# A change to a kernel

A Trainium2 kernel in Tile. Each change is traced through the code before it is run; then its result is given, and at the end why.

## The inputs

From the reference program:

~~~python
D_MODEL = 1024
BATCH = 1
SEQ = 256
DEPTH = 1
POOL_WIDTH = D_MODEL // 2
POOL_WINDOWS = (2, 4, 8, 16)
N_POOL_GROUPS = len(POOL_WINDOWS)
POOL_GROUP = POOL_WIDTH // N_POOL_GROUPS
N_HEADS = 8
HEAD_DIM = 64
ATTN_WIDTH = N_HEADS * HEAD_DIM
MOBA_BLOCK = 256
MOBA_TOPK = 3
Q_CHUNK = 32
D_FF = 4 * D_MODEL
N_BRANCHES = 2
IN_WIDTH = POOL_WIDTH + 3 * ATTN_WIDTH + N_BRANCHES * D_MODEL
EPS = 1e-6
NEG = -1e30
kernel_name = "hybrid_pool_moba_gated_block"
_drawn_inputs = setup_inputs
def setup_inputs(seed: int = 0) -> dict:
    key = jax.random.key(seed)
    ks = jax.random.split(key, 16)
    f32 = jnp.float32
    def nrm(k, shape, fan_in):
        return jax.random.normal(k, shape, f32) * (fan_in ** -0.5)
    def gain(k, shape):
        return 1.0 + 0.02 * jax.random.normal(k, shape, f32)
    L = DEPTH
    return {
        "x": jax.random.normal(ks[0], (BATCH, SEQ, D_MODEL), f32),
        "norm_mix_pre": gain(ks[1], (L, D_MODEL)),
        "w_in": nrm(ks[2], (L, D_MODEL, IN_WIDTH), D_MODEL),
        "b_gate": 0.01 * jax.random.normal(ks[3], (L, N_BRANCHES * D_MODEL), f32),
        "pool_w": nrm(ks[4], (L, N_POOL_GROUPS, POOL_GROUP, POOL_GROUP), POOL_GROUP),
        "pool_scale": gain(ks[5], (L, POOL_WIDTH)),
        "w_branch_pool": nrm(ks[6], (L, POOL_WIDTH, D_MODEL), POOL_WIDTH),
        "w_branch_attn": nrm(ks[7], (L, ATTN_WIDTH, D_MODEL), ATTN_WIDTH),
        "w_out": nrm(ks[8], (L, D_MODEL, D_MODEL), D_MODEL),
        "norm_mix_post": gain(ks[9], (L, D_MODEL)),
        "norm_mlp_pre": gain(ks[10], (L, D_MODEL)),
        "w_up": nrm(ks[11], (L, D_MODEL, D_FF), D_MODEL),
        "w_down": nrm(ks[12], (L, D_FF, D_MODEL), D_FF),
        "norm_mlp_post": gain(ks[13], (L, D_MODEL)),
    }
def setup_inputs(seed=0):
    import zlib
    import numpy as np
    out = dict(_drawn_inputs(seed))
    spreads = {}
    factors = {'norm_mix_pre': 3.095,
     'b_gate': 23.742,
     'pool_scale': 10.784,
     'norm_mix_post': 10.387,
     'norm_mlp_pre': 44.023,
     'norm_mlp_post': 54.194}
    for name, (base, spread) in spreads.items():
        noise = np.random.default_rng([zlib.crc32(name.encode()), seed]).standard_normal(out[name].shape)
        drawn = base * np.exp(spread * noise) if base else spread * noise
        out[name] = __import__('jax').numpy.asarray(drawn.astype(out[name].dtype))
    for name, factor in factors.items():
        out[name] = (out[name] * factor).astype(out[name].dtype)
    return out
~~~

## The kernel

This version passes the check below.

~~~python
from contextlib import ExitStack
import concourse.bass as bass
import concourse.tile as tile
from concourse import mybir
from concourse.masks import make_identity
from concourse._compat import with_exitstack
F32 = mybir.dt.float32
F32R = mybir.dt.float32r
BF16 = mybir.dt.bfloat16
AF = mybir.ActivationFunctionType
ALU = mybir.AluOpType
AX = mybir.AxisListType
ENG = mybir.EngineType
P = 128
D = 1024
S = 256
NT = S // P
KD = D // P
H = 8
DH = 64
PW = 512
AW = 512
NG = 4
DFF = 4096
EPS = 1e-6
QSCALE = DH ** -0.5
MASKED = -1e33
@with_exitstack
def hybrid_block(ctx: ExitStack, tc: tile.TileContext, x, norm_mix_pre, w_in, b_gate, pool_w, pool_scale,
                 w_branch_pool, w_branch_attn, w_out, norm_mix_post, norm_mlp_pre, w_up, w_down,
                 norm_mlp_post, out):
    nc = tc.nc
    ctx.enter_context(tc.manual_schedule(engines={ENG.PE, ENG.Activation, ENG.DVE, ENG.SP, ENG.Pool}))
    const = ctx.enter_context(tc.tile_pool(name="const", bufs=1))
    act = ctx.enter_context(tc.tile_pool(name="act", bufs=1))
    wraw = ctx.enter_context(tc.tile_pool(name="wraw", bufs=3))
    wspl = ctx.enter_context(tc.tile_pool(name="wspl", bufs=4))
    junk = ctx.enter_context(tc.tile_pool(name="junk", bufs=1))
    small = ctx.enter_context(tc.tile_pool(name="small", bufs=2))
    psum = ctx.enter_context(tc.tile_pool(name="psum", bufs=8, space=bass.MemoryType.PSUM))
    def bank(name):
        return psum.tile([P, 512], F32, tag="bank", name=name)
    mix = ExitStack()
    mixer = mix.enter_context(tc.tile_pool(name="mixer", bufs=1))
    fill = nc.const_aps.tensor(1.0, [P, P], BF16)
    busy = bank("busy")
    def keep_busy(n):
        for _ in range(n):
            nc.tensor.matmul(busy[:, 0:P], fill, fill, start=True, stop=True)
    keep_busy(26)
    eps = const.tile([P, 1], F32, name="eps")
    nc.vector.memset(eps, EPS)
    warm = const.tile([P, 1], F32, name="warm")
    nc.scalar.activation(warm, eps, AF.Sqrt)
    ident = const.tile([P, P], F32, name="ident")
    make_identity(nc, ident)
    class Block:
        def __init__(self, w, k0, nk, c0, n, name, by=None):
            self.w, self.k0, self.nk, self.c0, self.n, self.name, self.by = w, k0, nk, c0, n, name, by or nk
        def load(self, k=0):
            if k == 0:
                self.raw = wraw.tile([P, self.nk, self.n], F32, tag="raw", name=self.name + "_r")
            r0 = (self.k0 + k) * P
            nc.sync.dma_start(self.raw[:, k:k + self.by, :], self.w[
                r0:r0 + self.by * P, self.c0:self.c0 + self.n].rearrange("(k p) c -> p k c", p=P))
        def allot(self):
            self.hi = wspl.tile([P, self.nk, self.n], F32R, tag="hi", name=self.name + "_h")
            self.lo = wspl.tile([P, self.nk, self.n], F32R, tag="lo", name=self.name + "_l")
        def split_hi(self, k=0, eng=None):
            s = slice(k, k + self.by)
            if eng:
                eng.tensor_copy(self.hi[:, s, :], self.raw[:, s, :])
            else:
                nc.scalar.activation(self.hi[:, s, :], self.raw[:, s, :], AF.Copy)
        def split_lo(self, eng, k=0, c=slice(None)):
            s = slice(k, k + self.by)
            eng.tensor_tensor(self.lo[:, s, c], self.raw[:, s, c], self.hi[:, s, c].bitcast(F32), ALU.subtract)
        def split(self, shared):
            self.allot()
            for k in range(0, self.nk, self.by):
                self.split_piece(k, shared)
        def split_piece(self, k, shared, hi=None):
            cut = self.n * 11 // 16
            self.split_hi(k, hi)
            if shared:
                self.split_lo(nc.vector, k, slice(0, cut))
                self.split_lo(nc.gpsimd, k, slice(cut, self.n))
            else:
                self.split_lo(nc.vector, k)
        def load_all(self):
            for k in range(0, self.nk, self.by):
                self.load(k)
    NCH = DFF // 512
    order = []
    def group(w, c0, n, rows, name, by=None):
        nk = 2048 // n
        g = [Block(w, k0, nk, c0, n, f"{name}_{k0}", by) for k0 in range(rows.start, rows.stop, nk)]
        order.extend(g)
        return g
    all_k = range(0, KD)
    bv = [Block(w_in[0], k0, 4, PW + 2 * AW, 512, f"v_{k0}", by=1) for k0 in (0, 4)]
    bq = group(w_in[0], PW, 512, all_k, "q", by=2)
    bk = group(w_in[0], PW + AW, 512, all_k, "k")
    bp = group(w_in[0], 0, 512, all_k, "p")
    bg = [group(w_in[0], PW + 3 * AW + 512 * i, 512, all_k, f"g{i}") for i in range(4)]
    bb = [group(w[0], c * 512, 512, range(0, 4), f"b{n}{c}")
          for c in range(2) for n, w in (("p", w_branch_pool), ("a", w_branch_attn))]
    bo = group(w_out[0], 0, D, all_k, "o")
    bu, bd = [None] * NCH, [None] * NCH
    for j in (0, 1):
        bu[j] = group(w_up[0], j * 512, 512, all_k, f"up{j}")
    for j in range(NCH):
        bd[j] = group(w_down[0], 0, D, range(4 * j, 4 * j + 4), f"dn{j}")
        if j + 2 < NCH:
            bu[j + 2] = group(w_up[0], (j + 2) * 512, 512, all_k, f"up{j + 2}")
    done = [0, 0]
    shared = [b for g in bb + [bq, bo, bu[0], bu[1]] for b in g]
    def load_next():
        if done[0] < len(order):
            order[done[0]].load_all()
            done[0] += 1
    def next_block():
        done[1] += 1
        return order[done[1] - 1]
    def split_next(n=1):
        for _ in range(n):
            if done[1] < len(order):
                b = next_block()
                b.split(b in shared)
                load_next()
    x_sb = act.tile([P, NT, D], F32, name="x_sb")
    def load_x(t, n):
        c = slice(n * 512, (n + 1) * 512)
        nc.sync.dma_start(x_sb[:, t, c], x[0, t * P:(t + 1) * P, c])
    class Columns:
        def __init__(self, name, parts, tag):
            self.name, self.parts = name, parts
            self.n = sum(n for _, n in parts)
            self.row = mixer.tile([self.n, P], F32, tag=tag, name=name + "_row")
            self.col = const.tile([P, self.n], F32, name=name + "_col")
        def load(self):
            at = 0
            for src, n in self.parts:
                nc.sync.dma_start(self.row[at:at + n, :], src[0].rearrange("(k p) -> k p", p=P))
                at += n
        def turn(self):
            ps = bank(self.name + "_ps")
            nc.tensor.transpose(ps[:, 0:self.n], self.row, ident[0:self.n, 0:self.n])
            nc.vector.tensor_copy(self.col, ps[:, 0:self.n])
        def __getitem__(self, k):
            return self.col[:, k:k + 1]
    g_mix = Columns("g_mix", [(norm_mix_pre, KD)], "oTh")
    others = Columns("others", [(norm_mlp_pre, KD), (pool_scale, NG), (b_gate, 16)], "oTl")
    G_MLP, P_SCALE, B_GATE = 0, KD, KD + NG
    load_x(0, 0)
    load_x(0, 1)
    g_mix.load()
    crossed = [0, 4, 1, 5, 2, 6, 3, 7]
    for k in crossed:
        bv[k // 4].load(k % 4)
    load_x(1, 0)
    load_x(1, 1)
    load_next()
    others.load()
    dist = const.tile([P, 384], F32, name="dist")
    nc.gpsimd.iota(dist[:, 0:256], pattern=[[1, 256]], base=-P, channel_multiplier=-1,
                   allow_small_or_imprecise_dtypes=True)
    nc.gpsimd.iota(dist[:, 256:384], pattern=[[1, P]], base=0, channel_multiplier=-1,
                   allow_small_or_imprecise_dtypes=True)
    nc.gpsimd.affine_select(out=dist[:, 0:256], in_=dist[:, 0:256], compare_op=ALU.is_ge, fill=MASKED,
                            base=P, pattern=[[-1, 256]], channel_multiplier=1)
    nc.gpsimd.affine_select(out=dist[:, 256:384], in_=dist[:, 256:384], compare_op=ALU.is_ge, fill=MASKED,
                            base=0, pattern=[[-1, P]], channel_multiplier=1)
    def mm3(ps, whl, rhl, start, stop):
        (wh, wl), (rh, rl) = whl, rhl
        nc.tensor.matmul(ps, wh, rh, start=start, stop=False, skip_group_check=True)
        nc.tensor.matmul(ps, wh, rl, start=False, stop=False, skip_group_check=True)
        nc.tensor.matmul(ps, wl, rh, start=False, stop=stop, skip_group_check=True)
    def mm3_wide(pss, xhl, whl, start, stop):
        (xh, xl), (wh, wl) = xhl, whl
        for n, ps in enumerate(pss):
            c = slice(n * 512, (n + 1) * 512)
            nc.tensor.matmul(ps, xh, wh[:, c], start=start, stop=False, skip_group_check=True)
            nc.tensor.matmul(ps, xh, wl[:, c], start=False, stop=False, skip_group_check=True)
        for n, ps in enumerate(pss):
            c = slice(n * 512, (n + 1) * 512)
            nc.tensor.matmul(ps, xl, wh[:, c], start=False, stop=stop, skip_group_check=True)
    def tokens(hl, k, t):
        c = slice(t * P, (t + 1) * P)
        return hl[0][:, k, c], hl[1][:, k, c]
    def wide(blocks, k):
        b = blocks[k // 2]
        return b.hi[:, k % 2, :], b.lo[:, k % 2, :]
    def narrow(blocks, k, c=slice(0, 512)):
        b = blocks[k // 4]
        return b.hi[:, k % 4, c], b.lo[:, k % 4, c]
    def two(ps):
        return ps.rearrange("p (n s) -> p n s", n=2)
    def halves():
        return [(n, slice(n * 512, (n + 1) * 512)) for n in range(2)]
    def sumsq_act(src, ss, scale=1.0):
        o = junk.tile([P, 512], BF16, name="scr_a")[:, 0:src.shape[1]]
        nc.scalar.activation(o, src, AF.Square, scale=scale, accum_out=ss)
    def sumsq_dve(src, ss):
        o = junk.tile([P, 512], BF16, name="scr_v")[:, 0:src.shape[1]]
        nc.vector.scalar_tensor_tensor(o, src, 1.0, src, op0=ALU.mult, op1=ALU.mult, accum_out=ss)
    def sumsq(src, ss):
        sumsq_act(src[:, 0:512], ss[:, 0:1])
        sumsq_act(src[:, 512:768], ss[:, 1:2])
        sumsq_dve(src[:, 768:D], ss[:, 2:3])
    def rstd(ss, rr):
        m = small.tile([P, 1], F32, name="m")
        nc.vector.tensor_scalar(m, ss[:, 0:1], ss[:, 1:2], ss[:, 2:3], op0=ALU.add, op1=ALU.add)
        yield
        sq = small.tile([P, 1], F32, name="sq")
        nc.scalar.activation(sq, m, AF.Sqrt, bias=eps, scale=1.0 / D)
        v = small.tile([P, 1], F32, name="v")
        nc.vector.tensor_scalar(v, m, -0.5 / D, -0.5 * EPS, op0=ALU.mult, op1=ALU.add)
        yield
        r = small.tile([P, 1], F32, name="r")
        nc.vector.reciprocal(r, sq)
        a = small.tile([P, 1], F32, name="nwt")
        nc.vector.scalar_tensor_tensor(a, r, r, v, op0=ALU.mult, op1=ALU.mult)
        nc.vector.scalar_tensor_tensor(rr, a, 1.5, r, op0=ALU.add, op1=ALU.mult)
        yield
    def run(chain):
        for _ in chain:
            pass
    def turn(src, k4, name):
        ps = bank(name)
        for j in range(4):
            nc.tensor.transpose(ps[:, j * P:(j + 1) * P], src[:, (4 * k4 + j) * P:(4 * k4 + j + 1) * P], ident)
        return ps
    def scaled_parts(hl, k, t, ps, gain):
        c = slice(t * P, (t + 1) * P)
        v = ps[:, (k % 4) * P:(k % 4 + 1) * P]
        hi, lo = hl[0][:, k, c], hl[1][:, k, c]
        nc.scalar.activation(hi, v, AF.Copy, scale=gain)
        nc.vector.scalar_tensor_tensor(lo, v, gain, hi.bitcast(F32), op0=ALU.mult, op1=ALU.subtract)
    def turned_parts(hl, t, ps, g):
        for k in crossed:
            scaled_parts(hl, k, t, ps[k // 4], g(k))
    def parts(hi, lo, v):
        nc.scalar.activation(hi, v, AF.Copy)
        nc.vector.tensor_tensor(lo, v, hi.bitcast(F32), ALU.subtract)
    v_sb = mixer.tile([P, NT, AW], F32, name="v_sb")
    xs = act.tile([P, NT, D], F32, tag="xs", name="xs")
    u = tuple(act.tile([P, KD, S], F32R, tag=f"uT_{i}", name=f"u{i}") for i in "hl")
    v_sb = mixer.tile([P, NT, AW], F32, name="v_sb")
    u = tuple(act.tile([P, KD, S], F32R, tag=f"uT_{i}", name=f"u{i}") for i in "hl")
    rr = [const.tile([P, 1], F32, name=f"rr{t}") for t in range(NT)]
    def norm_x(t):
        ss = small.tile([P, 3], F32, name="ss")
        sumsq(x_sb[:, t, :], ss)
        yield
        yield from rstd(ss, rr[t])
    def turn_x(t):
        return [turn(x_sb[:, t, :], k4, f"x_ps{t}{k4}") for k4 in range(2)]
    def u_parts(k, t, ps):
        scaled_parts(u, k, t, ps[k // 4], g_mix[k])
    vps = [bank(f"v_ps{t}") for t in range(NT)]
    def v_rows(t, k, first, last):
        mm3(vps[t], tokens(u, k, t), narrow(bv, k), first, last)
    V, G = nc.vector, nc.gpsimd
    for b in bv:
        b.allot()
    xT = [turn(x_sb[:, 0, :], 0, "x_ps00")]
    g_mix.turn()
    xT.append(turn(x_sb[:, 0, :], 1, "x_ps01"))
    keep_busy(14)
    x1T = []
    for i, k in enumerate(crossed):
        u_parts(k, 0, xT)
        bv[k // 4].split_piece(k % 4, True)
        if i == 4:
            load_next()
        if i == KD - 1:
            x1T.append(turn(x_sb[:, 1, :], 0, "x_ps10"))
        v_rows(0, k, i == 0, i == KD - 1)
    load_next()
    x1T.append(turn(x_sb[:, 1, :], 1, "x_ps11"))
    for i, k in enumerate(crossed):
        u_parts(k, 1, x1T)
        v_rows(1, k, i == 0, i == KD - 1)
        if i == 3:
            for b in bq:
                b.allot()
            bq[0].split_piece(0, True)
    done[1] += 2
    bq[0].split_piece(2, True, nc.vector)
    bq[1].split_piece(0, True)
    bq[1].split_piece(2, True, nc.vector)
    load_next()
    load_next()
    others.turn()
    pw = const.tile([P, NG, P], F32, name="pw")
    nc.sync.dma_start(pw, pool_w[0].rearrange("g c d -> c g d"))
    spread = mixer.tile([P, S], F32, tag="pt0", name="spread")
    rrow = const.tile([P, S], F32, name="rrow")
    def norms_x():
        chains = [norm_x(t) for t in range(NT)]
        for c in chains:
            next(c)
        bk[0].allot()
        bk[0].split_hi()
        for _ in range(3):
            for c in chains:
                next(c)
        for t in range(NT):
            nc.vector.tensor_scalar(spread[:, t * P:(t + 1) * P], ident, 0.0, rr[t], op0=ALU.mult, op1=ALU.add)
        bk[0].split_lo(nc.vector)
        done[1] += 1
        load_next()
    def evac_v():
        for t in range(NT):
            nc.scalar.activation(v_sb[:, t, :], vps[t], AF.Copy, scale=rr[t])
    def turn_factors():
        rps = bank("rr_ps")
        for t in range(NT):
            nc.tensor.transpose(rps[:, t * P:(t + 1) * P], spread[:, t * P:(t + 1) * P], ident)
        nc.vector.tensor_copy(rrow, rps[:, 0:S])
    def by_token(dst, ps):
        nc.vector.tensor_tensor(dst, two(ps), rrow[:, None, :].to_broadcast([P, 2, S]), ALU.mult)
    prob = mixer.tile([P, H, 384], F32, tag="prob", name="prob")
    def fill_slopes(heads, eng):
        for h in heads:
            eng.tensor_scalar(prob[:, h, :], dist, 2.0 ** (-8.0 * (h + 1) / H), None, op0=ALU.mult)
    def features(blocks, f2, evac, name, ahead=2):
        ps = bank(f"{name}_ps{f2}")
        for j in range(2):
            c = slice((2 * f2 + j) * P, (2 * f2 + j + 1) * P)
            for k in range(KD):
                mm3(ps[:, j * S:(j + 1) * S], narrow(blocks, k, c), (u[0][:, k, :], u[1][:, k, :]), k == 0, k == KD - 1)
        if f2 == 0:
            split_next(ahead)
        evac(2 * f2, ps)
    stacked = mixer.tile([P, 2 * H, S], F32R, tag="sg", name="stacked")
    q2, k2 = stacked[:, 0:H, :], stacked[:, H:2 * H, :]
    ql = mixer.tile([P, 4, S], F32R, tag="q_yh", name="ql")
    own = [slice(i * DH, (i + 1) * DH) for i in range(2)]
    def evac_q(f, ps):
        v = two(ps)
        for i in range(2):
            hs = slice(2 * f + i, 2 * f + i + 3, 2)
            r, other = own[i], own[1 - i]
            nc.scalar.activation(q2[r, hs, :], v[r], AF.Copy, scale=QSCALE)
            nc.gpsimd.dma_start(q2[other, hs, :], q2[r, hs, :])
            nc.vector.scalar_tensor_tensor(ql[r, f:f + 2, :], v[r], QSCALE, q2[r, hs, :].bitcast(F32),
                                           op0=ALU.mult, op1=ALU.subtract)
    def evac_k(f, ps):
        v = mixer.tile([P, 2, S], F32, tag=f"pt{1 + f // 2}", name=f"k{f}")
        by_token(v, ps)
        for i in range(2):
            hs = slice(2 * f + i, 2 * f + i + 3, 2)
            r, other = own[i], own[1 - i]
            nc.scalar.activation(k2[r, hs, :], v[r], AF.Copy)
            nc.vector.tensor_tensor(k2[other, hs, :], v[r], k2[r, hs, :].bitcast(F32), ALU.subtract)
    norms_x()
    fill_slopes(range(4), nc.gpsimd)
    features(bq, 0, evac_q, "q", 1)
    evac_v()
    features(bq, 1, evac_q, "q")
    turn_factors()
    fill_slopes(range(4, H), nc.gpsimd)
    features(bk, 0, evac_k, "k")
    features(bk, 1, evac_k, "k")
    nmax = mixer.tile([P, H, 2], F32, name="nmax")
    ssum = mixer.tile([P, 2, H], F32, name="ssum")
    rsum = mixer.tile([P, 2, H], F32, name="rsum")
    spans = ((1, 0, 256), (0, 256, 384))
    def scores(hp):
        pss = [bank(f"s_ps{2 * hp + i}") for i in range(2)]
        for i in range(2):
            h, r = 2 * hp + i, own[i]
            for t in (1, 0):
                c, o = slice(t * P, (t + 1) * P), pss[i][:, (1 - t) * S:(2 - t) * S]
                nc.tensor.matmul(o, q2[:, h, c], k2[:, h, :], start=True, stop=False, skip_group_check=True)
                nc.tensor.matmul(o, ql[r, hp, c], k2[r, h, :], start=False, stop=True, skip_group_check=True)
        for i in range(2):
            h = 2 * hp + i
            for t, a, b in spans:
                nc.vector.scalar_tensor_tensor(prob[:, h, a:b], pss[i][:, a:b], rr[t], prob[:, h, a:b],
                                               op0=ALU.mult, op1=ALU.add)
        hs = slice(2 * hp, 2 * hp + 2)
        for t, a, b in spans:
            nc.vector.tensor_reduce(nmax[:, hs, t], prob[:, hs, a:b], axis=AX.X, op=ALU.max, negate=True)
        for h in range(2 * hp, 2 * hp + 2):
            for t, a, b in spans:
                nc.scalar.activation(prob[:, h, a:b], prob[:, h, a:b], AF.Exp, bias=nmax[:, h, t:t + 1],
                                     accum_out=ssum[:, t, h:h + 1])
    pTs = {}
    def turn_probs(hp):
        for h in range(2 * hp, 2 * hp + 2):
            pp = bank(f"t_ps{h}")
            nc.tensor.transpose(pp[:, 0:P], prob[:, h, 256:384], ident)
            nc.tensor.transpose(pp[:, P:2 * P], prob[:, h, 0:P], ident)
            nc.tensor.transpose(pp[:, 2 * P:3 * P], prob[:, h, P:2 * P], ident)
            pTs[h] = mixer.tile([P, 384], F32, tag="pT", name=f"pT{h}", bufs=4)
            nc.scalar.activation(pTs[h], pp[:, 0:384], AF.Copy)
    def attend(po, hp):
        for h in range(2 * hp, 2 * hp + 2):
            c = slice(h * DH, (h + 1) * DH)
            nc.tensor.matmul(po[0][:, c], pTs[h][:, 0:P], v_sb[:, 0, c], start=True, stop=True, skip_group_check=True)
            nc.tensor.matmul(po[1][:, c], pTs[h][:, P:2 * P], v_sb[:, 0, c], start=True, stop=False,
                             skip_group_check=True)
            nc.tensor.matmul(po[1][:, c], pTs[h][:, 2 * P:3 * P], v_sb[:, 1, c], start=False, stop=True,
                             skip_group_check=True)
    o_sb = mixer.tile([P, NT, AW], F32, name="o_sb")
    oT = tuple(mixer.tile([P, 4, S], F32R, tag=f"oT{i}", name=f"oT{i}") for i in "hl")
    def attended(po):
        nc.vector.reciprocal(rsum, ssum)
        for t in range(NT):
            nc.vector.tensor_tensor(o_sb[:, t, :].rearrange("p (h d) -> p h d", h=H),
                                    po[t].rearrange("p (h d) -> p h d", h=H),
                                    rsum[:, t, :, None].to_broadcast([P, H, DH]), ALU.mult)
    def turn_attended():
        for t in range(NT):
            c = slice(t * P, (t + 1) * P)
            ps = turn(o_sb[:, t, :], 0, f"ot_ps{t}")
            parts(oT[0][:, :, c], oT[1][:, :, c], ps.rearrange("p (f s) -> p f s", f=4))
    PAD = 16
    pt = [mixer.tile([P, NG, PAD + S], F32, tag=f"pt{i}", name=f"pt{i}") for i in range(3)]
    for i in range(3):
        nc.gpsimd.memset(pt[i][:, :, 0:PAD], 0.0)
    rc = const.tile([P, NG, PAD], F32, name="rc")
    nc.gpsimd.iota(rc, pattern=[[0, NG], [1, PAD]], base=1, channel_multiplier=0, allow_small_or_imprecise_dtypes=True)
    for g in range(NG):
        nc.gpsimd.tensor_scalar(rc[:, g, :], rc[:, g, :], float(2 << g), None, op0=ALU.min)
    def evac_p(f, ps):
        by_token(pt[0][:, f:f + 2, PAD:], ps)
    yT = []
    def pool(g):
        src, dst, sh = pt[0 if g == 0 else 1 + (g + 1) % 2], pt[1 + g % 2], 1 << g
        nc.vector.tensor_tensor(dst[:, g:, PAD:], src[:, g:, PAD:], src[:, g:, PAD - sh:PAD + S - sh], ALU.add)
        y = dst[:, g, :]
        nc.vector.tensor_tensor(y[:, PAD:2 * PAD], y[:, PAD:2 * PAD], rc[:, g, :], ALU.mult)
        nc.vector.tensor_tensor(y[:, PAD:2 * PAD], y[:, PAD:2 * PAD], pt[0][:, g, PAD:2 * PAD], ALU.subtract)
        nc.vector.scalar_tensor_tensor(y[:, 2 * PAD:], y[:, 2 * PAD:], 1.0 / (2 << g), pt[0][:, g, 2 * PAD:],
                                       op0=ALU.mult, op1=ALU.subtract)
        yT.append(y[:, PAD:])
    yp = []
    def split_pool():
        parts(pws[0], pws[1], pw)
        for g in range(NG):
            nc.scalar.activation(ys[0][:, g, :], yT[g], AF.Copy)
            nc.gpsimd.tensor_tensor(ys[1][:, g, :], yT[g], ys[0][:, g, :].bitcast(F32), ALU.subtract)
    def pool_project(g2):
        if not yp:
            yp.extend(mixer.tile([P, NG, S], F32R, tag=t, name=t[2:]) for t in ("q_yh", "k_yl"))
        ps = bank(f"y_ps{g2}")
        for j in range(2):
            g = 2 * g2 + j
            mm3(ps[:, j * S:(j + 1) * S], (pws[0][:, g, :], pws[1][:, g, :]), (ys[0][:, g, :], ys[1][:, g, :]),
                True, True)
        for j in range(2):
            g = 2 * g2 + j
            v, sc = ps[:, j * S:(j + 1) * S], others[P_SCALE + g]
            nc.scalar.activation(yp[0][:, g, :], v, AF.Copy, scale=sc)
            nc.vector.scalar_tensor_tensor(yp[1][:, g, :], v, sc, yp[0][:, g, :].bitcast(F32),
                                           op0=ALU.mult, op1=ALU.subtract)
    def gates(i, f2):
        def evac(f, ps):
            c = 4 * i + f
            by_token(sg[:, c:c + 2, :], ps)
            for j in range(2):
                nc.scalar.activation(sg[:, c + j, :], sg[:, c + j, :], AF.Sigmoid, bias=others[B_GATE + c + j])
        features(bg[i], f2, evac, f"g{i}")
    scores(0)
    scores(1)
    features(bp, 0, evac_p, "p")
    po = [bank(f"o_ps{t}") for t in range(NT)]
    turn_probs(0)
    features(bp, 1, evac_p, "p")
    turn_probs(1)
    scores(2)
    scores(3)
    sg = mixer.tile([P, 16, S], F32, tag="sg", name="sg")
    nc.vector.reciprocal(rc, rc)
    pool(0)
    pool(1)
    gates(0, 0)
    attend(po, 0)
    attend(po, 1)
    pool(2)
    pool(3)
    gates(0, 1)
    turn_probs(2)
    turn_probs(3)
    gates(1, 0)
    attend(po, 2)
    attend(po, 3)
    attended(po)
    ys_pws = mixer.tile([P, 2, NG, S + P], F32R, tag="prob", name="ys_pws")
    ys = [ys_pws[:, i, :, 0:S] for i in range(2)]
    pws = [ys_pws[:, i, :, S:S + P] for i in range(2)]
    gates(1, 1)
    turn_attended()
    split_pool()
    gates(2, 0)
    pool_project(0)
    gates(2, 1)
    pool_project(1)
    def broadcast(src, name):
        t = const.tile([P, D], F32, name=name)
        nc.sync.dma_start(t, bass.AP(tensor=src.tensor, offset=src.offset, ap=[[0, P], [1, D]]))
        return t
    g_mix_post = broadcast(norm_mix_post[0], "g_mix_post")
    g_mlp_post = broadcast(norm_mlp_post[0], "g_mlp_post")
    gates(3, 0)
    gates(3, 1)
    nc.scalar.activation(warm, eps, AF.Sqrt)
    m = tuple(act.tile([P, KD, S], F32R, tag=f"uT_{i}", name=f"m{i}") for i in "hl")
    for c in range(2):
        for f2 in range(2):
            f = 4 * c + 2 * f2
            pp, pa = bank(f"bp_ps{f}"), bank(f"ba_ps{f}")
            sp, sa = sg[:, f:f + 2, :], sg[:, 8 + f:10 + f, :]
            for ps, w, y, g in ((pp, bb[2 * c], yp, sp), (pa, bb[2 * c + 1], oT, sa)):
                for j in range(2):
                    cs = slice((2 * f2 + j) * P, (2 * f2 + j + 1) * P)
                    for k in range(4):
                        mm3(ps[:, j * S:(j + 1) * S], narrow(w, k, cs), (y[0][:, k, :], y[1][:, k, :]), k == 0, k == 3)
                nc.vector.tensor_tensor(g, two(ps), g, ALU.mult)
                if ps is pp and (c, f2) == (1, 1):
                    split_next()
            nc.gpsimd.tensor_tensor(sp, sp, sa, ALU.add)
            if c == 0 or f2 == 1:
                split_next()
            parts(m[0][:, f:f + 2, :], m[1][:, f:f + 2, :], sp)
            if c == 0:
                split_next()
    mix.close()
    work = ctx.enter_context(tc.tile_pool(name="work", bufs=2))
    h_sb = work.tile([P, NT, D], F32, name="h_sb", bufs=1)
    u2 = tuple(work.tile([P, KD, S], F32R, name=f"u2{i}", bufs=1) for i in "hl")
    def gained(dst, ps, g, c):
        nc.vector.tensor_tensor(dst[:, c], ps, g[:, c], ALU.mult)
    def out_proj(t, ks, pss, n=None):
        for k in ks:
            if n is None:
                mm3_wide(pss, tokens(m, k, t), wide(bo, k), k == 0, k == KD - 1)
            else:
                h, l = wide(bo, k)
                c = slice(n * 512, (n + 1) * 512)
                mm3(pss[n], tokens(m, k, t), (h[:, c], l[:, c]), k == 0, k == KD - 1)
    def resid(t, pss, meanwhile=None):
        h = h_sb[:, t, :]
        ss = small.tile([P, 3], F32, name="ss")
        rr = small.tile([P, 1], F32, name="rr")
        nc.gpsimd.memset(ss[:, 2:3], 0.0)
        sumsq_act(pss[0], ss[:, 0:1])
        gained(h, pss[0], g_mix_post, slice(0, 512))
        sumsq_act(pss[1], ss[:, 1:2])
        chain = rstd(ss, rr)
        next(chain)
        next(chain)
        gained(h, pss[1], g_mix_post, slice(512, D))
        if meanwhile:
            meanwhile()
        run(chain)
        for n, c in halves():
            nc.vector.scalar_tensor_tensor(h[:, c], h[:, c], rr, x_sb[:, t, c], op0=ALU.mult, op1=ALU.add)
    def split_on_pool():
        b = next_block()
        b.allot()
        b.split_hi()
        b.split_lo(nc.gpsimd)
        load_next()
    r2 = [const.tile([P, 1], F32, name=f"r2_{t}") for t in range(NT)]
    def row_factor(t):
        ss = small.tile([P, 3], F32, name="ss")
        rr = small.tile([P, 1], F32, name="rr")
        sumsq(h_sb[:, t, :], ss)
        run(rstd(ss, rr))
        nc.vector.tensor_tensor(r2[t], rr, rr, ALU.mult)
    def up_parts(j):
        return tuple(work.tile([P, 4, S], F32R, tag=f"a{i}", name=f"a{i}{j}") for i in "hl")
    def squared_relu(ps, name):
        r = work.tile([P, 512], F32, tag="relu", name="relu" + name)
        nc.scalar.activation(r, ps, AF.Relu)
        a = work.tile([P, 512], F32, tag="a", name="a" + name)
        nc.vector.tensor_tensor(a, ps, r, ALU.mult)
        return a
    a0 = up_parts(0)
    def up_tokens(t, ks, ps):
        for k in ks:
            mm3(ps, tokens(u2, k, t), narrow(bu[0], k), k == 0, k == 7)
    def up_turned(t, a):
        ps = turn(a, 0, f"ut_ps{t}")
        c = slice(t * P, (t + 1) * P)
        parts(a0[0][:, :, c], a0[1][:, :, c], ps.rearrange("p (f s) -> p f s", f=4))
    def up_half(j, f2, a):
        ps = bank(f"up_ps{j}_{f2}")
        for i in range(2):
            cs = slice((2 * f2 + i) * P, (2 * f2 + i + 1) * P)
            for k in range(KD):
                mm3(ps[:, i * S:(i + 1) * S], narrow(bu[j], k, cs), (u2[0][:, k, :], u2[1][:, k, :]),
                    k == 0, k == KD - 1)
        if f2 == 0:
            split_next(2)
        q = two(squared_relu(ps, f"{j}_{f2}"))
        parts(a[0][:, 2 * f2:2 * f2 + 2, :], a[1][:, 2 * f2:2 * f2 + 2, :], q)
    po = [[bank(f"wo_ps{t}{n}") for n in range(2)] for t in range(NT)]
    def g_mlp(k):
        return others[G_MLP + k]
    out_proj(0, range(KD), po[0])
    resid(0, po[0])
    out_proj(1, range(4), po[1])
    split_next()
    split_on_pool()
    hT = [turn(h_sb[:, 0, :], k4, f"h_ps0{k4}") for k4 in range(2)]
    turned_parts(u2, 0, hT, g_mlp)
    out_proj(1, range(4, KD - 2), po[1])
    for n in range(2):
        out_proj(1, range(KD - 2, KD), po[1], n)
    resid(1, po[1], split_on_pool)
    p0 = bank("up_ps0_0")
    up_tokens(0, range(KD - 2), p0)
    hT = [turn(h_sb[:, 1, :], 0, "h_ps10")]
    up_tokens(0, range(KD - 2, KD - 1), p0)
    hT.append(turn(h_sb[:, 1, :], 1, "h_ps11"))
    up_tokens(0, range(KD - 1, KD), p0)
    turned_parts(u2, 1, hT, g_mlp)
    at = squared_relu(p0, "0_0")
    p1 = bank("up_ps0_1")
    up_tokens(1, crossed, p1)
    split_next()
    up_turned(0, at)
    row_factor(0)
    at = squared_relu(p1, "0_1")
    a1 = up_parts(1)
    up_half(1, 0, a1)
    up_turned(1, at)
    row_factor(1)
    up_half(1, 1, a1)
    pd = [[bank(f"d_ps{t}{n}") for n in range(2)] for t in range(NT)]
    o_out = work.tile([P, NT, D], F32, name="o_out", bufs=1)
    def finish(t):
        o = o_out[:, t, :]
        ss = small.tile([P, 3], F32, name="ss")
        rr = small.tile([P, 1], F32, name="rr")
        def gain(a, b):
            nc.vector.scalar_tensor_tensor(o[:, a:b], pd[t][a // 512][:, a % 512:a % 512 + b - a], r2[t],
                                           g_mlp_post[:, a:b], op0=ALU.mult, op1=ALU.mult)
        nc.gpsimd.memset(ss[:, 2:3], 0.0)
        sumsq_act(pd[t][0], ss[:, 0:1], r2[t])
        gain(0, 512)
        sumsq_act(pd[t][1], ss[:, 1:2], r2[t])
        chain = rstd(ss, rr)
        next(chain)
        next(chain)
        gain(512, 768)
        nc.scalar.activation(o[:, 768:D], pd[t][1][:, 256:512], AF.Copy, scale=r2[t])
        nc.gpsimd.tensor_tensor(o[:, 768:D], o[:, 768:D], g_mlp_post[:, 768:D], ALU.mult)
        run(chain)
        for a, b in ((0, 384), (384, 768), (768, D)):
            nc.vector.scalar_tensor_tensor(o[:, a:b], o[:, a:b], rr, h_sb[:, t, a:b], op0=ALU.mult, op1=ALU.add)
            nc.sync.dma_start(out[0, t * P:(t + 1) * P, a:b], o[:, a:b])
    prev, nxt = a0, a1
    for j in range(NCH):
        last = j == NCH - 1
        for t, k in [(t, k) for t in range(NT) for k in range(4)]:
            if last and t == NT - 1:
                continue
            mm3_wide(pd[t], tokens(prev, k, t), wide(bd[j], k), j == 0 and k == 0, last and k == 3)
        split_next(2)
        if last:
            break
        if j + 2 < NCH:
            a = up_parts(j + 2)
            up_half(j + 2, 0, a)
            up_half(j + 2, 1, a)
        else:
            a = None
        prev, nxt = nxt, a
    finish(0)
    for n, c in halves():
        for k in range(4):
            h, l = wide(bd[-1], k)
            mm3(pd[1][n], tokens(prev, k, 1), (h[:, c], l[:, c]), False, k == 3)
    finish(1)
_INS = ["x", "norm_mix_pre", "w_in", "b_gate", "pool_w", "pool_scale", "w_branch_pool", "w_branch_attn", "w_out",
        "norm_mix_post", "norm_mlp_pre", "w_up", "w_down", "norm_mlp_post"]
_OUTS = [((1, S, D), "float32")]
def kernel(**inputs):
    import numpy as _np
    import concourse.bacc as _bacc
    import concourse.tile as _tile
    from concourse import mybir as _mybir
    from concourse.bass_utils import run_bass_kernel_spmd as _run
    nc = _bacc.Bacc("TRN2", target_bir_lowering=False, num_devices=1)
    arrays, args = {}, []
    for name in _INS:
        a = _np.ascontiguousarray(inputs[name])
        arrays[f"in_{name}_dram"] = a
        args.append(nc.dram_tensor(f"in_{name}_dram", a.shape, _mybir.dt.from_np(a.dtype), kind="ExternalInput").ap())
    for i, (shape, dtype) in enumerate(_OUTS):
        dt = _mybir.dt.from_np(_np.dtype(dtype))
        args.append(nc.dram_tensor(f"out_{i}_dram", shape, dt, kind="ExternalOutput").ap())
    with _tile.TileContext(nc) as tc:
        hybrid_block(tc, *args)
    r = _run(nc, [arrays], core_ids=[0])
    got = tuple(r.results[0][f"out_{i}_dram"] for i in range(len(_OUTS)))
    return got[0]
~~~

## The check

Each version is built for the chip and then run in the instruction-level simulator with its race detector on. The run must end, and the outputs must be finite and agree with the reference within bounds. A version can fail by a data race, a semaphore race, a deadlock, NaN or inf, wrong values, a read of memory that it has not written, or a refusal by the build. The simulator fills memory that was never written with NaN and refuses most reads of bytes that still belong to an earlier tile. Tile gives a tile its slot at its first write; tiles of one tag take their slots in the order in which the code first writes them, while other ready work may be reordered; a deadlock over slots is found when the kernel is built.

## Change 1, to the kernel above

~~~diff
--- before.py
+++ after.py
@@ -325,15 +325,19 @@
     def fill_slopes(heads, eng):
         for h in heads:
             eng.tensor_scalar(prob[:, h, :], dist, 2.0 ** (-8.0 * (h + 1) / H), None, op0=ALU.mult)
-    def features(blocks, f2, evac, name, ahead=2):
+    def features(blocks, f2, evac, name, ahead=2, early=None):
         ps = bank(f"{name}_ps{f2}")
         for j in range(2):
             c = slice((2 * f2 + j) * P, (2 * f2 + j + 1) * P)
             for k in range(KD):
                 mm3(ps[:, j * S:(j + 1) * S], narrow(blocks, k, c), (u[0][:, k, :], u[1][:, k, :]), k == 0, k == KD - 1)
+        if early:
+            early(2 * f2, ps)
         if f2 == 0:
             split_next(ahead)
-        evac(2 * f2, ps)
+        if evac:
+            evac(2 * f2, ps)
+        return ps
     stacked = mixer.tile([P, 2 * H, S], F32R, tag="sg", name="stacked")
     q2, k2 = stacked[:, 0:H, :], stacked[:, H:2 * H, :]
     ql = mixer.tile([P, 4, S], F32R, tag="q_yh", name="ql")
@@ -348,7 +352,7 @@
             nc.vector.scalar_tensor_tensor(ql[r, f:f + 2, :], v[r], QSCALE, q2[r, hs, :].bitcast(F32),
                                            op0=ALU.mult, op1=ALU.subtract)
     def evac_k(f, ps):
-        v = mixer.tile([P, 2, S], F32, tag=f"pt{1 + f // 2}", name=f"k{f}")
+        v = mixer.tile([P, 2, S], F32, tag=("pt1", "k_yl")[f // 2], name=f"k{f}")
         by_token(v, ps)
         for i in range(2):
             hs = slice(2 * f + i, 2 * f + i + 3, 2)
@@ -362,8 +366,8 @@
     features(bq, 1, evac_q, "q")
     turn_factors()
     fill_slopes(range(4, H), nc.gpsimd)
-    features(bk, 0, evac_k, "k")
-    features(bk, 1, evac_k, "k")
+    features(bk, 0, None, "k", early=evac_k)
+    k_ps1 = features(bk, 1, None, "k")
     nmax = mixer.tile([P, H, 2], F32, name="nmax")
     ssum = mixer.tile([P, 2, H], F32, name="ssum")
     rsum = mixer.tile([P, 2, H], F32, name="rsum")
@@ -461,12 +465,15 @@
     def gates(i, f2):
         def evac(f, ps):
             c = 4 * i + f
-            by_token(sg[:, c:c + 2, :], ps)
             for j in range(2):
                 nc.scalar.activation(sg[:, c + j, :], sg[:, c + j, :], AF.Sigmoid, bias=others[B_GATE + c + j])
-        features(bg[i], f2, evac, f"g{i}")
+        def early(f, ps):
+            by_token(sg[:, 4 * i + f:4 * i + f + 2, :], ps)
+        features(bg[i], f2, evac, f"g{i}", early=early)
+    nc.scalar.activation(warm, eps, AF.Exp)
     scores(0)
     scores(1)
+    evac_k(2, k_ps1)
     features(bp, 0, evac_p, "p")
     po = [bank(f"o_ps{t}") for t in range(NT)]
     turn_probs(0)
~~~

### Trace

1. The hunks in diff order.
   - `features` gains `early`, called after the matmuls and before `split_next`. `evac` becomes optional, and `ps` is returned.
   - `evac_k` takes its `v` from tag `pt1` (f=0) or `k_yl` (f=2) instead of `pt1`/`pt2`.
   - The bk calls: f2=0 evacuates through `early`. f2=1 only fills a bank, kept as `k_ps1`.
   - `gates`: `by_token` into `sg` moves to `early`, and the Sigmoids stay in `evac`.
   - A new `nc.scalar.activation(warm, eps, AF.Exp)` appears, and `evac_k(2, k_ps1)` now stands after `scores(1)`.

2. `features` control flow. For bk, f2=0: 2 x 8 `mm3` into `k_ps0`, `early(0, ps)` runs evac_k(0), `split_next(2)` splits the two bp blocks, `evac` is None and is skipped. For bk, f2=1: 16 `mm3`, no early, no split, and `ps` is returned. For bq and bp, `early=None` leaves the old order. The number of `split_next` calls is unchanged, so `done[1]` and the block order stay the same. Every path is defined.

3. Do `scores(0)` and `scores(1)` read heads whose K is not written yet? evac_k(f) uses `hs = slice(2 * f + i, 2 * f + i + 3, 2)`. With f=0, i=0 gives heads 0 and 2, and i=1 gives heads 1 and 3. For each, `k2[r, hs]` receives the high part and `k2[other, hs]` the low part, so all 128 partitions of heads 0..3 are filled. `scores(0)` reads heads 0,1 and `scores(1)` reads heads 2,3, always as `k2[:, h, :]` or `k2[r, h, :]`. `ql[r, hp, c]` for hp 0 and 1 was written by evac_q(0), and q2 is complete after evac_q(2). No read touches heads 4..7.

4. Is evac_k(2) early enough for the rest? With f=2 it writes heads 4,6 and 5,7. The first readers are `scores(2)` and `scores(3)`, which stand after `evac_k(2, k_ps1)`, after both bp features and after `turn_probs(1)`. Tile draws the read-after-write edges between DVE/ACT writers and PE readers. Producer precedes consumer in the code.

5. Tag `pt1`. First writers are k0 (`by_token` in evac_k(0)), then `pt[1]` through `nc.gpsimd.memset(pt[i][:, :, 0:PAD], 0.0)`. That memset runs in the definition section, before `scores(0)`. All readers of k0 (ACT copies, DVE subtracts) are in features(bk, 0). The Pool queue waits on work that does not depend on Pool's later instructions.

6. Tag `pt2` now holds only `pt[2]`. Would a late k2 tile in it have collided with the memset? It is no longer there, so the slot keeps its size of 4 x 272 x 4 = 4352 bytes and has a single tenant.

7. Tag `k_yl`. Tenants are tile `k2` `[P, 2, S]` F32 = 2048 bytes, then `yp[1]` `[P, NG, S]` = 4096 bytes. The slot was already 4096, so there is no growth. The first write of `k2` is the deferred `by_token`, after `scores(1)`. The first write of `yp[1]` is in `pool_project(0)`, after gates(2, 0). Order of first writes matches, and the tile's last readers are the subtracts of evac_k(2). `v` is written in full before the slices are read.

8. PSUM: could holding `k_ps1` starve the eight bank slots? At its fill, v_ps0/1 are released by evac_v, q banks by evac_q, rr_ps by `turn_factors` and k_ps0 by the early evac. During `scores(1)` the largest held set is k_ps1, s_ps0, s_ps1, s_ps2, s_ps3: five. p_ps0 makes six, t_ps0 and t_ps1 eight if nothing had drained. `po` is only created as tiles and takes slots at `attend`. The next request, p_ps1, waits at worst for releases by DVE work on scores already issued on PE. No such release needs a later PE instruction.

9. Could engine queues in code order close a cycle around evac_k(2)? DVE: scores(0) and scores(1) adds and maxima, then `by_token` on k_ps1 (PE finished it before scores(0)), then subtracts waiting for ACT copies. ACT: the Exps of scores(0..1), then these copies. The Exps need `nmax`, earlier on DVE. The copies need `by_token`, also earlier than the subtracts. PE's features(bp, 0) needs the bp splits, issued in features(bk, 0). Everything points backwards, so there is no loop.

10. `wspl` slots, 4 per tag: bv0, bv1, bq0, bq1, then bk0, bk1 reuse bv, bp0, bp1 reuse bq, and g0 blocks reuse bk. The g0 splits are issued in features(bp, 0), after features(bk, 1) finished reading bk on PE. Deferring the evacuation adds no reader of bk. The early evac in features(bk, 0) merely precedes the bp splits on DVE/ACT, and it needs only k_ps0 and `rrow`, which `turn_factors` writes beforehand.

11. `gates`. For i=0, f2=0: `early(0, ps)` writes `sg[:, 0:2, :]`, splits follow, then Sigmoid on 0 and 1. For i=1, f2=1: early writes 6:8 and Sigmoid covers 6, 7. For i=3, f2=1: 14:16. The indices equal the old ones, and early runs for both f2 values. The first write of `sg` takes the slot of `stacked`, whose last readers are the PE matmuls of scores(3), issued before gates(0, 0). DVE waits there a little sooner. Those matmuls need score banks drained by earlier DVE ops and K from evac_k(2), also earlier on DVE. The suspicion of a cycle through `sg` ends there.

12. Does moving `by_token` ahead of the splits make PE depend on something new? The bg[0] blocks read by gates(0, 0) were split in features(bp, 0). The next blocks' splits still follow its matmuls. Nothing is missing.

13. The new Exp activation: `eps` is 1e-6 and `warm` is `[P, 1]` F32 in SBUF, a legal ScalarE operand pair. The result is about 1, finite, and nothing reads `warm`. The later Sqrt overwrites it on the same engine under Tile's tracking. The Trainium skill on ScalarE tables says the compiler places loads before activations that need them, so the Sigmoid and Copy calls still get theirs.

14. Bank collisions: k_ps1 is read only by DVE, since ACT reads `v` in SBUF. The Trainium skill's PSUM page makes same-bank access by two engines an error, and live tiles occupy separate banks here with tracked order. `k2[other, hs]` and `k2[r, hs]` cover disjoint partitions, and the operands are the same as before apart from the tag.

15. Weighing: no fault was found. The riskiest new access is the deferred `by_token` into the `k_yl` slot from a bank held across four score banks. It is closed by `yp` being first written in `pool_project(0)` and by heads 0..3 being fully covered by evac_k(0). The forecast is that the version passes with unchanged values.

Verdict before the run: it passes the check (chance of passing: 94 in 100).

### Result

The version passed the check.

## Why change 1 passed

A near version deadlocked:

~~~text
DeadlockException: Deadlock detected!
Tile g1_4_r_751 (needed by I-752, InstDMACopy from kernel.py::64) is waiting for a slot of tag 'raw' of pool 'wraw' (bufs=3); all of that tag's slots are held by g0_0_r_444, g0_4_r_576, g1_0_r_582.
Tile k2_692 (needed by I-693, InstTensorTensor from kernel.py::323) is waiting for a slot of tag 'pt2' of pool 'mixer' (bufs=1); all of that tag's slots are held by pt2_641.
If the tiles on a line above must be live at the same time, raise bufs= for their tag or give some of them another tag.
  line 707, in kernel: with _tile.TileContext(nc) as tc:
~~~

From that version to this one:

~~~diff
--- before.py
+++ after.py
@@ -353,5 +353,5 @@
                                            op0=ALU.mult, op1=ALU.subtract)
     def evac_k(f, ps):
-        v = mixer.tile([P, 2, S], F32, tag=f"pt{1 + f // 2}", name=f"k{f}")
+        v = mixer.tile([P, 2, S], F32, tag=("pt1", "k_yl")[f // 2], name=f"k{f}")
         by_token(v, ps)
         for i in range(2):
~~~

The place most likely to break is the slot behind `v` in the deferred `evac_k(2, k_ps1)`. The definition section runs `nc.gpsimd.memset(pt[i][:, :, 0:PAD], 0.0)` before `scores(0)`, so by then `pt[2]` has claimed the only slot of `pt2`. It stays live through `pool(1)`, `pool(2)` and `pool(3)`, and through its `yT` views in `split_pool`.

The near version kept `tag=f"pt{1 + f // 2}"`, which is `pt2` for f=2. Its `by_token` into `k2_692` waited for a slot held by `pt2_641`. The pool work that uses `pt2_641` stands later in the code, on DVE behind that `by_token`, so the slot could never be released. The message names this pair. Its `raw` line is likely downstream: g0_0 and g0_4 hold raw slots until splits that come after `evac_k(2)`, so the load of g1_4 cannot start.

`("pt1", "k_yl")[f // 2]` puts the deferred tile in `k_yl`, whose other tenant, `yp[1]`, is first written only in `pool_project(0)`. The f=0 tile stays in `pt1`, and its evacuation still precedes the memset. The deciding rule comes from the check's statement and the message: a slot goes to the tile written first, and with bufs=1 the next tile waits until the first is released.

The trace in hindsight. Step 7 decided it: `k_yl` takes the 2048-byte `k2` tile first, and the 4096-byte `yp[1]` is first written in `pool_project(0)`. Step 6 raised the `pt2` collision and dropped it because the tile is no longer there, without following the cycle; the near run shows that cycle is real. Step 5 placed the memset correctly, before `scores(0)`. The result settles for the check, whose build finds a deadlock over slots, the doubts over bank slots (step 8), queue cycles (steps 9 and 11) and weight slots (step 10). Step 13's view of table loads on a chip is not run.

To carry over. When a tile's first write is moved later in the code, list every other tenant of its tag in first-write order, including padding memsets, and check that the tenant now ahead of it is released without needing any instruction queued behind the moved write.
